# A change to a kernel

A Trainium2 kernel in raw Bass. Each change is traced through the code before it is run; then its result is given, and at the end why.

## The inputs

From the reference program:

~~~python
D_MODEL = 2048
BATCH = 1
SEQ = 256
DEPTH = 1
D_RNN = 2048
N_RNN_BLOCKS = 8
RNN_BLOCK = D_RNN // N_RNN_BLOCKS
CONV_WIDTH = 4
LRU_C = 8.0
N_Q_HEADS = 32
N_KV_HEADS = 4
HEAD_DIM = 64
Q_GROUP = N_Q_HEADS // N_KV_HEADS
WINDOW = 128
ATTN_BLOCK = 128
ROPE_THETA = 10000.0
D_FF = 4 * D_MODEL
RMS_EPS = 1e-6
NEG_INF = -1e30
IN_SPLITS = (D_RNN, D_RNN, N_Q_HEADS * HEAD_DIM, N_KV_HEADS * HEAD_DIM, N_KV_HEADS * HEAD_DIM, D_MODEL, D_MODEL)
IN_OFFSETS = tuple(int(o) for o in np.cumsum(IN_SPLITS)[:-1])
D_IN = int(sum(IN_SPLITS))
ATT_HEADS = 8
ATT_QK_DIM = 64
ATT_V_DIM = 2 * ATT_QK_DIM
D_ATT = ATT_HEADS * ATT_V_DIM
D_ATT_QK = ATT_HEADS * 2 * ATT_QK_DIM
Q_BLOCK = 128
D_SSM = D_MODEL // 2
SSM_GROUP = 16
SSM_GROUPS = D_SSM // SSM_GROUP
SSM_STATE = 64
DT_MIN = 1e-3
DT_MAX = 1e-1
IN_SIZES = (D_ATT_QK, D_ATT_QK, D_ATT, D_ATT, D_SSM, D_SSM, D_MODEL, D_MODEL)
N_IN = sum(IN_SIZES)
_drawn_inputs = setup_inputs
def setup_inputs(seed=0):
    out = dict(first_inputs(seed))
    for name, value in second_inputs(seed + 1).items():
        if name != "x":
            out[name + "_2"] = value
    return out
def setup_inputs(seed=0):
    import zlib
    import numpy as np
    out = dict(_drawn_inputs(seed))
    spreads = {}
    factors = {'b_rg_a': 8.0,
     'b_rg_x': 8.0,
     'attn_sinks': 3.726,
     'ln_gain_2': 8.0,
     'q_norm_gain_2': 8.0,
     'k_norm_gain_2': 8.0,
     'lambda_q1_2': 8.0,
     'lambda_k1_2': 8.0,
     'lambda_q2_2': 64.0,
     'lambda_k2_2': 64.0,
     'subln_gain_2': 64.0,
     'ssm_lambda_re_2': 64.0,
     'ssm_lambda_im_2': 64.0,
     'ssm_log_dt_2': 64.0,
     'ssm_b_re_2': 64.0,
     'ssm_b_im_2': 64.0,
     'ssm_c_re_2': 64.0,
     'ssm_c_im_2': 64.0,
     'ssm_d_2': 7.525,
     'w_glu_2': 3.001,
     'b_glu_2': 64.0}
    for name, (base, spread) in spreads.items():
        noise = np.random.default_rng([zlib.crc32(name.encode()), seed]).standard_normal(out[name].shape)
        drawn = base * np.exp(spread * noise) if base else spread * noise
        out[name] = __import__('jax').numpy.asarray(drawn.astype(out[name].dtype))
    for name, factor in factors.items():
        out[name] = (out[name] * factor).astype(out[name].dtype)
    return out
~~~

## The kernel

This version passes the check below. Parts that the changes do not touch are left out, as marked.

~~~python
from contextlib import ExitStack, contextmanager
import numpy as np
import concourse.bass as bass
from concourse import mybir
P = 128
F32 = mybir.dt.float32
F32R = mybir.dt.float32r
I32 = mybir.dt.int32
ALU = mybir.AluOpType
ACT = mybir.ActivationFunctionType
AX = mybir.AxisListType
ds = bass.ds
SEQ, D, DFF = 256, 2048, 8192
TT = SEQ // P
KT = D // P
NC = 512
QPC = NC // P
RING = 4
LEAD = RING - 1
NH = D // NC
# ... lines 21 to 32 left out
        self.eng, self.sem, self.base, self.n, self.at, self.per = eng, sem, 0, 0, None, 0
    def mark(self, ins):
        ins.then_inc(self.sem, 1)
        self.n += 1
        return ins
# ... lines 38 to 47 left out
        self.at, self.per, self.n = i, per, 0
# ... lines 49 to 51 left out
        self.at, self.n = None, 0
FIRST_ROWS = [("norm_mix_pre", 16), ("conv_w", 64), ("conv_b", 16), ("b_rg_a", 16), ("b_rg_x", 16)]
SECOND_ROWS = [("lru_lambda", 16), ("norm_mlp_pre", 16), ("ln_gain_2", 16), ("ssm_d_2", 8), ("b_glu_2", 8),
               ("ssm_lambda_re_2", 32), ("ssm_lambda_im_2", 32)]
def columns(rows):
    at, out = 0, {}
# ... lines 58 to 62 left out
COL1, COL2 = columns(FIRST_ROWS), columns(SECOND_ROWS)
def griffin_block_then_ssm_block(nc, a, inv_freq, out):
    with ExitStack() as ctx:
        def sb(name, shape, dt=F32):
# ... lines 67 to 73 left out
        def sem(name):
            return ctx.enter_context(nc.semaphore(name))
# ... lines 76 to 78 left out
        h_hi = sb("h_hi", [P, KT, SEQ], F32R)
        h_lo = sb("h_lo", [P, KT, SEQ], F32R)
        slab_dg, slab_dgr = two_views("slab_dg", [P, 2 * KT, SEQ])
        slab_d, slab_g = slab_dg[:, 0:KT, :], slab_dg[:, KT:2 * KT, :]
# ... lines 83 to 87 left out
        stg = sb("stg", [P, TT, NC])
        tmp = sb("tmp", [P, TT, NC])
        tmp2 = sb("tmp2", [P, TT, NC])
        pt1 = sb("pt1", [P, P])
        pt2 = sb("pt2", [P, P])
        ident = sb("ident", [P, P])
        cosb = sb("cosb", [P, TT, 32])
        sinb = sb("sinb", [P, TT, 32])
# ... lines 96 to 99 left out
        v_tok = sb("v_tok", [P, TT, SEQ])
        sinks = sb("sinks", [P, 32])
        mask = sb("mask", [P, 3 * P])
        ssq = sb("ssq", [P, TT, NH])
# ... lines 104 to 121 left out
        acc = [ps(f"acc{n}", [P, 2 * NC]) for n in range(2)]
        tps = ps("tps", [P, 2 * NC])
        side = [ps(f"side{n}", [P, NC]) for n in range(2)]
        raw_landed = [sem(f"raw_landed{s}") for s in range(RING)]
        acc_free = [sem(f"acc_free{n}") for n in range(2)]
        hi_ready, lo_ready, pe_used = sem("hi_ready"), sem("lo_ready"), sem("pe_used")
        stg_ready, tps_ready, tps_hi = sem("stg_ready"), sem("tps_ready"), sem("tps_hi")
        tps_free = sem("tps_free")
        x_landed, rows_landed, side_landed = sem("x_landed"), sem("rows_landed"), sem("side_landed")
        post_landed, lam_landed, b_landed = sem("post_landed"), sem("lam_landed"), sem("b_landed")
        out_landed = sem("out_landed")
        ident_ready, pt_ready, cols_ready = sem("ident_ready"), sem("pt_ready"), sem("cols_ready")
        mask_ready, mask2_ready, v_ready = sem("mask_ready"), sem("mask2_ready"), sem("v_ready")
        ang_ready, sin_ready, lam_exp = sem("ang_ready"), sem("sin_ready"), sem("lam_exp")
        e_lam_ready, lam_ready = sem("e_lam_ready"), sem("lam_ready")
        a_chain, v_chain, g_chain = sem("a_chain"), sem("v_chain"), sem("g_chain")
        sq_ready, ms_ready, rstd_ready = sem("sq_ready"), sem("ms_ready"), sem("rstd_ready")
        x_new, row_ready, row_copied = sem("x_new"), sem("row_ready"), sem("row_copied")
        sc_ready, sc_read, neg_ready = sem("sc_ready"), sem("sc_read"), sem("neg_ready")
        exp_ready, pt_done, pt_copied = sem("exp_ready"), sem("pt_done"), sem("pt_copied")
        pv_done, att_out = sem("pv_done"), sem("att_out")
# ... lines 143 to 149 stand in the diff
        b_copied, c_ready, c_turned = sem("b_copied"), sem("c_ready"), sem("c_turned")
        c_copied = sem("c_copied")
# ... lines 152 to 162 left out
        w_in, w_up, w_down = a["w_in"][0], a["w_mlp_up"][0], a["w_mlp_down"][0]
# ... lines 164 to 166 left out
        o_k = 3 * D
# ... lines 168 to 172 left out
        S = KT // 2
        K8 = 8
        PAIR = S + K8 // 2
        U_KV, U_QX = 0, 1
        U_YR = U_QX + 2 * NH
# ... lines 178 to 180 left out
        U_END = U_MLP + 8 * NH
        U_U = U_END
        U_ZS = U_U + 2
        U_Q = U_ZS + 2
        U_GLU = U_Q + 8
# ... lines 186 to 188 left out
        G_U, G_ZS, G_Q, G_GLU = U_U * S, U_ZS * S, U_Q * S, U_GLU * S
# ... lines 190 to 192 left out
        T_K, T_QX = NH, NH + 1
        T_MIX = T_QX + 2 * NH
        T_MLP_IN = T_MIX + NH
        T_MLP = T_MLP_IN + NH
        T_N2 = T_MLP + 4 * NH
        T_A = T_N2 + NH
        T_B = T_A + 2 * NH
        H_X, H_ATT, H_MIX, H_MLP_IN, H_MLP = 0, NH, 2 * NH, 3 * NH, 4 * NH
# ... lines 201 to 229 left out
        def span(i, stride, const, n=1):
            return slice(const, const + n) if i is None else ds(i * stride + const, n)
        block = ctx.enter_context(nc.Block())
        @block.sync
# ... lines 234 to 252 stand in the diff
                src = weights[k0 * P:(k0 + 2) * P, col]
                sp.dma_start(raw[:, s % RING, :, :], src.rearrange("(t p) n -> p t n", p=P)).then_inc(raw_landed[s % RING], 16)
            def unit(weights, col, g0, k_tiles=KT, k0=0):
                for s in range(k_tiles // 2):
# ... lines 257 to 263 stand in the diff
            with sp.Fori(1, 3) as i:
                for j in range(2):
                    unit(w_in, ds(past(i, 2 * NC, o_yr + j * NC), NC), past(i, 2 * S, (U_YR + j) * S))
            with sp.Fori(1, NH + 1) as i:
# ... lines 268 to 303 left out
        def _(pool):
# ... lines 305 to 332 left out
            for n in range(5):
                pool.wait_ge(ms_ready, n + 1)
                pool.tensor_tensor(small[:, 6:8], small[:, 4:6], neg_half[:, 0:2], ALU.pow).then_inc(rstd_ready, 1)
# ... lines 336 to 342 stand in the diff
                            for b in range(2):
# ... lines 344 to 349 left out
                    pool.dma_start(slab_f[:, 0:8, :].rearrange("p k c -> p (k c)"),
                                   a["norm_mix_post"].broadcast_to([P, D])).then_inc(post_landed, 16)
                    pool.dma_start(slab_f[:, 8:16, :].rearrange("p k c -> p (k c)"),
                                   a["norm_mlp_post"].broadcast_to([P, D])).then_inc(post_landed, 16)
# ... lines 354 to 394 left out
        x_tok = slab_i[:, :, :].rearrange("p (t k) c -> p t (k c)", t=TT)
        e_tok = slab_e[:, :, :].rearrange("p (t k) c -> p t (k c)", t=TT)
# ... lines 397 to 404 left out
        rstd, half_rstd = small[:, 6:8], small[:, 10:12]
        row = t_low
        def tok(bank):
            return bank[:, :].rearrange("p (t n) -> p t n", t=TT)
        def feat(bank):
            return bank[:, :].rearrange("p (k c) -> p k c", c=SEQ)
        def x_bank(c, b):
            if c % 2 == 0:
                return tps[:, b * SEQ:(b + 1) * SEQ]
            return side[b // 2][:, b % 2 * SEQ:(b % 2 + 1) * SEQ]
# ... lines 415 to 424 left out
        def _(act):
            chain = Chain(act, a_chain)
            def settle():
                act.wait_ge(ident_ready, 1)
            def split_hi(i, stride, const, j):
                act.wait_ge(raw_landed[j % RING], lin(i, stride // RING * 16, 16 * ((const + j) // RING + 1)))
                if i is not None or const + j >= RING:
                    act.wait_ge(pe_used, lin(i, stride, const + j - LEAD))
                nc.scalar.activation(w_hi[:, j % RING], raw[:, j % RING], ACT.Copy).then_inc(hi_ready, 1)
            def steps(i, stride, const, hooks=None, subgroups=S, start=0):
                for j in range(start, subgroups):
                    split_hi(i, stride, const, j + LEAD)
                    for f in (hooks or {}).get(j, []):
                        f()
            def unit_over(i, stride, const):
                act.wait_ge(pe_used, lin(i, stride, const + S))
            def evac_hi(dest, t_index, scale=1.0):
                act.wait_ge(tps_ready, t_index)
                settle()
                if isinstance(scale, float):
                    nc.scalar.activation(dest, feat(tps), ACT.Copy, scale=scale).then_inc(tps_hi, 1)
                    return
                for b in range(QPC):
# ... lines 448 to 475 stand in the diff
                nc.scalar.activation(pi2[:, 1, :], pi2[:, 0, :], ACT.Sin, scale=0.5).then_inc(sin_ready, 1)
            def exponentials():
                act.wait_ge(lam_exp, 1)
# ... lines 479 to 491 stand in the diff
                    settle()
                    nc.scalar.activation(k_c[:, :].unsqueeze(1), k_t[:, span(i, 1, c), :], ACT.Copy)
                    nc.scalar.activation(q_c, feat(tps), ACT.Copy).then_inc(tps_free, 1)
                def exps(h):
# ... lines 496 to 499 left out
                    nc.scalar.activation(prob[h % 2][:, 0:P], prob[h % 2][:, 0:P], ACT.Exp, bias=att[:, h, 2:3],
                                         accum_out=att[:, h, 4:5])
                    nc.scalar.activation(prob[h % 2][:, P:], prob[h % 2][:, P:], ACT.Exp, bias=att[:, h, 3:4],
                                         accum_out=att[:, h, 5:6]).then_inc(exp_ready, 1)
                def pt_copy(h):
# ... lines 505 to 507 left out
                    nc.scalar.activation(prob_t[h % 2], tps[:, 0:3 * P], ACT.Copy).then_inc(pt_copied, 1)
# ... lines 509 to 512 left out
                    places.append(((at + TURN_AFTER[units] + 1) // 2, lambda h=h: pt_copy(h)))
# ... lines 514 to 538 stand in the diff
                nc.scalar.activation(slab_er[:, c * QPC:(c + 1) * QPC, :], a4, ACT.Copy).then_inc(y_hi_ready, 1)
            for c in range(NH):
                u = U_YR + c
                def gates():
# ... lines 543 to 548 left out
                    for m in range(QPC):
                        ins = nc.scalar.activation(i4[:, m, :], side[m // 2][:, m % 2 * SEQ:(m % 2 + 1) * SEQ], ACT.Tanh,
                                                   scale=0.5, bias=half_b[:, KT + c * QPC + m:KT + c * QPC + m + 1])
# ... lines 552 to 566 left out
                if c:
# ... lines 568 to 576 stand in the diff
                steps(i, 4 * S, u * S, hooks)
                if n % 2 == 0:
                    unit_over(i, 4 * S, u * S)
                    if n == 2:
# ... lines 581 to 587 stand in the diff
            with act.Fori(0, NH - 1) as i:
# ... lines 589 to 593 left out
            for c in range(NH):
                u = U_OUT + c
                steps(None, 0, u * S, {3: [lambda: mix_high(None, NH - 1)]} if c == 0 else None)
                unit_over(None, 0, u * S)
                for t in range(TT):
# ... lines 599 to 617 stand in the diff
            act.wait_ge(rstd_ready, 3)
            with act.Fori(0, NH) as f:
                for n in range(8):
# ... lines 621 to 623 left out
                    if n < 4:
                        unit_over(f, 8 * S, (U_MLP + n) * S)
                        act.wait_ge(stg_ready, f * 4 + (T_MLP + n))
                        for t in range(TT):
                            ins = nc.scalar.activation(tmp[:, t, :], tok(acc[(U_MLP + n) % 2])[:, t, :], ACT.Relu,
                                                       scale=rstd[:, t:t + 1])
# ... lines 630 to 632 left out
            for t in range(TT):
                ins = nc.scalar.activation(slab_h[:, 8 * t:8 * t + 8, :].rearrange("p k c -> p (k c)"), e_tok[:, t, :], ACT.Square,
                                           accum_out=ssq[:, t, 0:1])
            ins.then_inc(sq_ready, 1)
# ... lines 637 to 641 left out
            ln_gain = pt2[:, COL2["ln_gain_2"]:COL2["ln_gain_2"] + KT]
            for c in range(NH):
                if c >= 2:
                    steps(None, 0, G_U, None, c - 1, start=c - 2)
# ... lines 646 to 653 stand in the diff
                act.wait_ge(z_ready, c + 1)
                nc.scalar.activation(tmp[:, :, :], stg[:, :, :], ACT.Tanh, scale=0.5).then_inc(tanh_ready, 1)
            def ks(i, c):
                settle()
                for j in range(4):
                    ins = nc.scalar.activation(k_round[:, j, :], t_row, ACT.Identity,
                                               scale=s5p[:, 7, span(i, 8, 4 * c + j)], bias=c_round)
# ... lines 661 to 681 left out
            def c_copy(i, c):
                act.wait_ge(c_turned, lin(i, 2, c + 1))
                nc.scalar.activation(c_t[:, 0, :], tps[:, 2 * P:3 * P], ACT.Copy)
                nc.scalar.activation(c_t[:, 1:3, :], tps[:, 2 * P:4 * P].rearrange("p (n c) -> p n c", n=2), ACT.Copy,
                                     scale=-1.0).then_inc(c_copied, 1)
# ... lines 687 to 798 left out
        def _(dve):
            chain = Chain(dve, v_chain)
            V = nc.vector
            def split_lo(i, stride, const, j):
                dve.wait_ge(hi_ready, lin(i, stride, const + j + 1))
                V.tensor_tensor(w_lo[:, j % RING], raw[:, j % RING], w_hi[:, j % RING].bitcast(F32), ALU.subtract)\
                    .then_inc(lo_ready, 1)
            def steps(i, stride, const, hooks=None, subgroups=S, start=0):
                for j in range(start, subgroups):
                    split_lo(i, stride, const, j + LEAD)
                    for f in (hooks or {}).get(j, []):
                        f()
            def unit_over(i, stride, const):
                dve.wait_ge(pe_used, lin(i, stride, const + S))
            def evac_lo(hi, lo, hi_index, scale=1.0):
                dve.wait_ge(tps_hi, hi_index)
                if isinstance(scale, float):
                    V.scalar_tensor_tensor(lo, feat(tps), scale, hi.bitcast(F32), ALU.mult, ALU.subtract)\
                        .then_inc(tps_free, 1)
                    return
                for b in range(QPC):
                    ins = V.scalar_tensor_tensor(lo[:, b, :], tps[:, b * SEQ:(b + 1) * SEQ], scale[:, b:b + 1],
                                                 hi[:, b, :].bitcast(F32), ALU.mult, ALU.subtract)
                ins.then_inc(tps_free, 1)
            def mean_square(columns, sq_index):
                dve.wait_ge(sq_ready, sq_index)
                if columns > 1:
                    chain.link(V.tensor_reduce(small[:, 8:10], ssq[:, :, 0:columns], AX.X, ALU.add))
                    src = small[:, 8:10]
                else:
                    src = ssq[:, :, 0]
                V.tensor_scalar(small[:, 4:6], src, 1.0 / D, EPS, ALU.mult, ALU.add).then_inc(ms_ready, 1)
            def reduce_angle(x, k, r):
                chain.link(V.tensor_scalar(k, x, 1.0 / TWO_PI, ROUND, ALU.mult, ALU.add))
                chain.link(V.tensor_scalar(k, k, ROUND, None, ALU.subtract))
                chain.link(V.scalar_tensor_tensor(r, k, -PI_A, x, ALU.mult, ALU.add))
# ... lines 835 to 850 stand in the diff
                chain.link(V.tensor_scalar(lru[:, 2, :], lam, -1.0, None, ALU.mult))
                chain.link(V.tensor_tensor(lru[:, 0, :], lam, lru[:, 2, :], ALU.max))
                dve.wait_ge(side_landed, 64)
# ... lines 854 to 860 left out
                chain.mark(V.tensor_scalar(half_b[:, :], pt1[:, COL1["b_rg_a"]:COL1["b_rg_a"] + 32], 0.5, None, ALU.mult))
                reduce_angle(pi2[:, 2, :], pi2[:, 3, :], pi2[:, 0, :]).then_inc(ang_ready, 1)
            def cosines_and_lambda():
                dve.wait_ge(sin_ready, 1)
# ... lines 865 to 870 stand in the diff
                log_dt = s5p[:, 10:12, :].rearrange("p a t -> p (a t)").rearrange("p (t h) -> p t h", h=2)
# ... lines 872 to 885 left out
            def softplus():
# ... lines 887 to 901 left out
            def rotate(bank, heads, t, dest, twice):
# ... lines 903 to 909 left out
                for d in dest:
                    chain.mark(V.tensor_tensor(d[:, :, 0, :], xc[:, :, 0, :], xs[:, :, 1, :], ALU.subtract))
                    ins = V.tensor_tensor(d[:, :, 1, :], xc[:, :, 1, :], xs[:, :, 0, :], ALU.add)
# ... lines 913 to 920 stand in the diff
                ins = rotate(tok(acc[0]), 4, t, [both[:, :, e] for e in range(2)], t == TT - 1)
            ins.then_inc(stg_ready, 1)
            dve.wait_ge(stg_ready, T_K + 1)
            dve.sem_inc(acc_free[0], 1)
            def rotate_q(i, c):
                unit_over(i, 2 * S, (U_QX + 2 * c) * S)
                if i is None:
                    dve.wait_ge(tps_ready, T_K + 1)
# ... lines 929 to 934 left out
            def attention(i, c, units):
# ... lines 936 to 946 left out
                def finish(h):
# ... lines 948 to 951 left out
                    if h == 0:
                        dve.wait_ge(tps_ready, lin(i, 2, 2 * c + T_QX + 1))
# ... lines 954 to 957 left out
                    ins.then_inc(att_out if h < 7 else stg_ready, 1)
                places = []
                for h in range(8):
                    at = SCORES_AT[units][h]
# ... lines 962 to 967 stand in the diff
            steps(None, 0, U_QX * S)
            rotate_q(None, 0)
            with dve.Fori(0, NH - 1) as i:
# ... lines 971 to 981 stand in the diff
            def conv(c, taps):
                dve.wait_ge(acc_free[0], c + 2)
                chain.wait()
                for k in taps:
# ... lines 986 to 998 left out
                        chain.wait()
# ... lines 1000 to 1006 stand in the diff
                at = slice(c * QPC, (c + 1) * QPC)
                dve.wait_ge(y_hi_ready, c + 1)
                chain.mark(V.tensor_tensor(slab_ir[:, at, :], a4, slab_er[:, at, :].bitcast(F32), ALU.subtract))
            for c in range(NH):
# ... lines 1011 to 1031 left out
                             5: conv_b, 6: [states]}
                else:
# ... lines 1034 to 1039 stand in the diff
                u = U_MIX + 4 * c + n
                steps(i, 4 * S, u * S, hooks)
                if n % 2:
                    unit_over(i, 4 * S, u * S)
                    dve.wait_ge(acc_free[(u - 1) % 2], lin(i, 2, (u - 1) // 2 + 1))
                    V.scalar_tensor_tensor((tmp2 if n == 1 else tmp)[:, :, :], tmp[:, :, :], 1.0, tok(acc[u % 2]),
                                           ALU.add, ALU.mult).then_inc(acc_free[u % 2], 1)
                if n == 3:
                    dve.wait_ge(acc_free[u % 2], lin(i, 2, u // 2 + 1))
                    dve.wait_ge(tps_ready, lin(i, 1, T_MIX + c))
# ... lines 1050 to 1062 left out
            for c in range(NH):
# ... lines 1064 to 1066 left out
                dve.wait_ge(sq_ready, c + 2)
                dve.wait_ge(post_landed, 48)
                V.tensor_tensor(e_tok[:, :, at], tok(acc[u % 2]), post[:, 0:1, at].broadcast_to([P, TT, NC]), ALU.mult)\
                    .then_inc(acc_free[u % 2], 1)
            def residual(c, scaled):
                at = slice(c * NC, (c + 1) * NC)
                for t in range(TT):
# ... lines 1074 to 1086 stand in the diff
            dve.wait_ge(rstd_ready, 2)
            mlp_gain = pt2[:, COL2["norm_mlp_pre"]:COL2["norm_mlp_pre"] + KT]
            for c in range(NH):
                residual(c, e_tok)
# ... lines 1091 to 1094 left out
            dve.sem_inc(stg_ready, NH)
            dve.wait_ge(x_new, 4)
# ... lines 1097 to 1160 left out
            def b_bar():
# ... lines 1162 to 1173 left out
                V.memset(v_tok[:, 0, :], 0.0).then_inc(t_ready, 1)
            for c in range(NH):
                if c >= 2:
                    steps(None, 0, G_U, None, c - 1, start=c - 2)
                x_low(c, H_N2, ln_gain)
            mean_square(NH, 8)
            steps(None, 0, G_U, {4: [s5_angles]}, start=2)
# ... lines 1181 to 1187 stand in the diff
                V.tensor_tensor(u_feat[:, c * QPC:(c + 1) * QPC, :], feat(acc[(U_U + c) % 2]), rows, ALU.mult)\
                    .then_inc(acc_free[(U_U + c) % 2], 1)
            def z_out(c):
# ... lines 1191 to 1193 left out
                V.tensor_tensor(xc4, feat(acc[(U_ZS + c) % 2]), rows, ALU.mult).then_inc(z_ready, 1)
                dve.wait_ge(z_ready, c + 1)
                dve.sem_inc(acc_free[(U_ZS + c) % 2], 1)
# ... lines 1197 to 1380 left out
        def _(pe):
            T = nc.tensor
            def unit(i, g_stride, g0, u_stride, u, hi, lo, by_feature=False, hooks=None, before=None, k_tiles=KT):
                par = u % 2
                hooks, before = hooks or {}, before or {}
                if i is not None or u >= 2:
                    pe.wait_ge(acc_free[par], lin(i, u_stride // 2, u // 2))
                for s in range(k_tiles // 2):
                    for f in before.get(s, []):
                        f()
                    pe.wait_ge(lo_ready, lin(i, g_stride, g0 + s + 1))
                    for e in range(2):
                        k = 2 * s + e
                        first, last = k == 0, k == k_tiles - 1
                        wh, wl = w_hi[:, s % RING, e, :], w_lo[:, s % RING, e, :]
                        if by_feature:
                            for m in range(QPC):
                                o = acc[par][:, m * SEQ:(m + 1) * SEQ]
                                c = slice(m * P, (m + 1) * P)
                                T.matmul(o, wh[:, c], hi[:, k, :], start=first and m % 2 == 0, stop=False,
                                         skip_group_check=True)
                                T.matmul(o, wh[:, c], lo[:, k, :], start=False, stop=False, skip_group_check=True)
                                ins = T.matmul(o, wl[:, c], hi[:, k, :], start=False, stop=last, skip_group_check=True)
                        else:
                            for t in range(TT):
                                o = acc[par][:, t * NC:(t + 1) * NC]
                                c = slice(t * P, (t + 1) * P)
                                T.matmul(o, hi[:, k, c], wh, start=first, stop=False)
                                T.matmul(o, hi[:, k, c], wl, start=False, stop=False)
                                ins = T.matmul(o, lo[:, k, c], wh, start=False, stop=last)
                        if e == 1:
                            ins.then_inc(pe_used, 1)
                        for f in hooks.get(k, []):
                            f()
            def turn(i, stride, t_index, blocks=QPC):
                pe.wait_ge(stg_ready, lin(i, stride, t_index + 1))
                if i is not None or t_index:
                    pe.wait_ge(tps_free, lin(i, stride, t_index))
                for t in range(TT):
                    for b in range(blocks):
# ... lines 1421 to 1435 stand in the diff
                                          x_tok[:, t, c * NC + b * P:c * NC + (b + 1) * P], ident[:, :])
                ins.then_inc(tps_ready, 1)
            pe.wait_ge(ident_ready, 1)
            pe.wait_ge(rows_landed, 16 * (len(FIRST_ROWS) + len(SECOND_ROWS)))
# ... lines 1440 to 1447 stand in the diff
                        pe.wait_ge(tps_free, lin(i, 2, 2 * c + T_QX + 1))
# ... lines 1449 to 1462 left out
                def by_v(h):
# ... lines 1464 to 1471 left out
                    T.matmul(tps[:, at + 64:at + P], pt[:, 2 * P:3 * P], v[1], start=False, stop=True).then_inc(pv_done, 1)
                places = [(2, lambda: turn(i, 2, T_QX + 2 * c))]
                for h in range(8):
                    at = SCORES_AT[units][h]
                    places.append((at, lambda h=h: scores(h)))
# ... lines 1477 to 1483 stand in the diff
                beside_xr, beside_q = attention(i, 0, 2)
                beside_q.setdefault(KT - 2, []).append(lambda: turn(i, 2, T_QX + 1))
                unit(i, 2 * S, (U_QX + 1) * S, 2, U_QX + 1, h_hi, h_lo, by_feature=True, hooks=beside_xr)
# ... lines 1487 to 1515 left out
            for c in range(NH):
                unit(None, 0, (U_OUT + c) * S, 0, U_OUT + c, slab_dr, slab_gr,
                     hooks={5: [lambda: turn(None, 0, T_MIX + NH - 1)]} if c == 0 else None,
                     before={6: [lambda: pe.wait_ge(tps_free, T_MIX + NH)]} if c == 0 else None)
            for c in range(NH):
                turn_x(c, T_MLP_IN, 0)
            pe.wait_ge(tps_free, T_MLP_IN + NH)
            with pe.Fori(0, NH) as f:
                for n in range(8):
                    hooks = {5: [lambda c=n - 1: turn(f, 4, T_MLP + c)]} if 1 <= n <= 4 else None
                    before = {6: [lambda: pe.wait_ge(tps_free, f * 4 + (T_MLP + 4))]} if n == 4 else None
                    hi, lo = (h_hi, h_lo) if n < 4 else (slab_dr, slab_gr)
# ... lines 1528 to 1545 stand in the diff
            def turn_b(i, c):
# ... lines 1547 to 1658 left out
~~~

## The check

Each version is built for the chip and then run in the instruction-level simulator with its race detector on. The run must end, and the outputs must be finite and agree with the reference within bounds. A version can fail by a data race, a semaphore race, a deadlock, NaN or inf, wrong values, a read of memory that it has not written, or a refusal by the build. The simulator fills memory that was never written with NaN and refuses most reads of bytes that still belong to an earlier tile.

## Change 1, to the kernel above

~~~diff
--- before.py
+++ after.py
@@ -143,7 +143,7 @@
         rgw_landed = [sem(f"rgw_landed{n}") for n in range(2)]
         conv_ready, rg_done, w_ready = sem("conv_ready"), sem("rg_done"), sem("w_ready")
         d_ready, root_ready, y_ready = sem("d_ready"), sem("root_ready"), sem("y_ready")
-        y_hi_ready = sem("y_hi_ready")
+        y_hi_ready, gelu_ready = sem("y_hi_ready"), sem("gelu_ready")
         z_ready, tanh_ready, zs_ready = sem("z_ready"), sem("tanh_ready"), sem("zs_ready")
         s5_ang, s5_trig, t_ready = sem("s5_ang"), sem("s5_trig"), sem("t_ready")
         u_tile_ready, b_ready, b_turned = sem("u_tile_ready"), sem("b_ready"), sem("b_turned")
@@ -234,19 +234,6 @@
         def _(sp):
             x_in = a["x"][0].rearrange("(t p) d -> p t d", p=P)
             x_view = slab_i[:, :, :].rearrange("p (t k) c -> p t (k c)", t=TT)
-            sp.dma_start(x_view, x_in).then_inc(x_landed, 16)
-            for rows, tile in ((FIRST_ROWS, 0), (SECOND_ROWS, 1)):
-                at = 0
-                for name, n in rows:
-                    src = a[name]
-                    if name == "conv_w":
-                        src = src[0].rearrange("w (r c) -> (w r) c", c=P)
-                    elif len(src.shape) == 3:
-                        src = src[0].rearrange("(r g) s -> r (g s)", g=2)
-                    else:
-                        src = src[0].rearrange("(r c) -> r c", c=P)
-                    sp.dma_start(stg[at:at + n, tile, 0:P], src).then_inc(rows_landed, 16)
-                    at += n
             def load(weights, col, k0, g, s):
                 if not isinstance(g, int) or g >= RING:
                     sp.wait_ge(lo_ready, g - LEAD)
@@ -257,7 +244,13 @@
                     load(weights, col, k0 + 2 * s, g0 + s, s)
             def past(i, stride, const):
                 return i * stride + (const - stride)
-            unit(w_in, slice(o_k, o_k + NC), U_KV * S)
+            for c in range(NH):
+                at = slice(c * NC, (c + 1) * NC)
+                sp.dma_start(x_view[:, :, at], x_in[:, :, at]).then_inc(x_landed, 16)
+                if c < LEAD:
+                    load(w_in, slice(o_k, o_k + NC), 2 * c, U_KV * S + c, c)
+            for s in range(LEAD, S):
+                load(w_in, slice(o_k, o_k + NC), 2 * s, U_KV * S + s, s)
             with sp.Fori(1, NH + 1) as i:
                 unit(w_in, ds(past(i, NC, o_q), NC), past(i, 2 * S, U_QX * S))
                 unit(w_in, ds(past(i, NC, o_xr), NC), past(i, 2 * S, (U_QX + 1) * S))
@@ -336,7 +329,7 @@
                 if n == 0:
                     for c in range(NH):
                         if c == 1:
-                            pool.wait_ge(stg_ready, NH)
+                            pool.wait_ge(tps_ready, NH)
                         if c >= 2:
                             pool.wait_ge(rg_done, c - 1)
                         for g, name in enumerate(("w_rg_a", "w_rg_x")):
@@ -448,28 +441,37 @@
                     ins = nc.scalar.activation(dest[:, b, :], tps[:, b * SEQ:(b + 1) * SEQ], ACT.Copy,
                                                scale=scale[:, b:b + 1])
                 ins.then_inc(tps_hi, 1)
-            act.wait_ge(x_landed, 16)
-            for t in range(TT):
-                ins = nc.scalar.activation(slab_d[:, 8 * t:8 * t + 8, :].rearrange("p k c -> p (k c)"), x_tok[:, t, :], ACT.Square,
-                                           accum_out=ssq[:, t, 0:1])
-            ins.then_inc(sq_ready, 1)
+            for rows, tile in ((FIRST_ROWS, 0), (SECOND_ROWS, 1)):
+                at = 0
+                for name, n in rows:
+                    src = a[name]
+                    if name == "conv_w":
+                        src = src[0].rearrange("w (r c) -> (w r) c", c=P)
+                    elif len(src.shape) == 3:
+                        src = src[0].rearrange("(r g) s -> r (g s)", g=2)
+                    else:
+                        src = src[0].rearrange("(r c) -> r c", c=P)
+                    act.dma_start(stg[at:at + n, tile, 0:P], src).then_inc(rows_landed, 16)
+                    at += n
             act.wait_ge(pt_ready, 1)
             nc.scalar.activation(pt1[:, :], tps[:, 0:P], ACT.Copy)
             nc.scalar.activation(pt2[:, :], tps[:, P:2 * P], ACT.Copy).then_inc(cols_ready, 1)
-            def h_chunk(c, t0, col):
-                if c:
-                    act.wait_ge(tps_ready, t0 + c)
+            def x_high(c, t0, col):
+                act.wait_ge(tps_ready, t0 + c + 1)
+                for b in range(QPC):
+                    at = c * QPC + b
+                    ins = nc.scalar.activation(h_hi[:, at, :], x_bank(c, b), ACT.Copy, scale=col[:, at:at + 1])
+                ins.then_inc(tps_hi, 1)
+            def x_squares(c, first_x):
+                if first_x is None:
+                    act.wait_ge(x_landed, 16 * NH)
+                else:
+                    act.wait_ge(x_new, first_x + c + 1)
                 for t in range(TT):
-                    ins = nc.scalar.activation(stg[:, t, :], x_tok[:, t, c * NC:(c + 1) * NC], ACT.Copy,
-                                               scale=rstd[:, t:t + 1])
-                ins.then_inc(stg_ready, 1)
-                evac_hi(h_hi[:, c * QPC:(c + 1) * QPC, :], t0 + c + 1, col[:, c * QPC:(c + 1) * QPC])
-            def first_unit(t0, const, col, hooks=None):
-                for c in range(NH):
-                    if c >= 2:
-                        steps(None, 0, const, hooks, c - 1, start=c - 2)
-                    h_chunk(c, t0, col)
-                steps(None, 0, const, hooks, start=2)
+                    ins = nc.scalar.activation(e_tok[:, t, c * NC:(c + 1) * NC], x_tok[:, t, c * NC:(c + 1) * NC],
+                                               ACT.Square, accum_out=ssq[:, t, c:c + 1])
+                if c == NH - 1:
+                    ins.then_inc(sq_ready, 1)
             def rotary_sines():
                 act.wait_ge(ang_ready, 1)
                 nc.scalar.activation(sinb[:, :, :], pi2[:, 0, :], ACT.Sin)
@@ -479,13 +481,26 @@
                 nc.scalar.activation(lam4[:, 2:4], lam4[:, 0:2], ACT.Exp)
                 nc.scalar.activation(s5p[:, 2, :], s5p[:, 9, :], ACT.Exp).then_inc(lam_exp, 1)
                 nc.scalar.activation(lru[:, 1, :], lru[:, 0, :], ACT.Exp, scale=-1.0).then_inc(e_lam_ready, 1)
-            for j in range(LEAD):
-                split_hi(None, 0, 0, j)
+            def row_copy(index):
+                act.wait_ge(row_ready, index)
+                nc.scalar.activation(row[:, :], side[0][:, 0:SEQ], ACT.Copy).then_inc(row_copied, 1)
+            mix_gain = pt1[:, COL1["norm_mix_pre"]:COL1["norm_mix_pre"] + KT]
+            x_high(0, 0, mix_gain)
+            split_hi(None, 0, 0, 0)
+            split_hi(None, 0, 0, 1)
+            x_high(1, 0, mix_gain)
+            split_hi(None, 0, 0, 2)
+            hooks = {0: [lambda: x_squares(0, None), lambda: x_squares(1, None)], 1: [lambda: x_squares(2, None), lambda: x_squares(3, None)],
+                     4: [rotary_sines], 5: [exponentials]}
+            for c in range(2, NH):
+                x_high(c, 0, mix_gain)
+                steps(None, 0, U_KV * S, hooks, c - 1, start=c - 2)
+            steps(None, 0, U_KV * S, hooks, start=2)
+            unit_over(None, 0, U_KV * S)
             act.wait_ge(rstd_ready, 1)
-            first_unit(0, U_KV * S, pt1[:, COL1["norm_mix_pre"]:COL1["norm_mix_pre"] + KT],
-                       {3: [rotary_sines], 5: [exponentials]})
-            unit_over(None, 0, U_KV * S)
-            nc.scalar.activation(v_tok[:, :, :], tok(acc[0])[:, :, SEQ:2 * SEQ], ACT.Copy).then_inc(v_ready, 1)
+            for t in range(TT):
+                ins = nc.scalar.activation(v_tok[:, t, :], tok(acc[0])[:, t, SEQ:2 * SEQ], ACT.Copy, scale=rstd[:, t:t + 1])
+            ins.then_inc(v_ready, 1)
             def attention(i, c, units):
                 def q_copy():
                     act.wait_ge(tps_ready, lin(i, 2, 2 * c + T_QX + 1))
@@ -514,25 +529,19 @@
                 return placed(places, S, units)
             def y_att_high(i, c):
                 evac_hi(slab_fr[:, span(i, QPC, QPC * c, QPC), :], lin(i, 2, 2 * c + T_QX + 2))
-            def xr_out(i, c):
-                unit_over(i, 2 * S, (U_QX + 1 + 2 * c) * S)
-                settle()
-                nc.scalar.activation(slab_d[:, span(i, QPC, QPC * c, QPC), :], feat(acc[0]), ACT.Copy).then_inc(acc_free[0], 1)
             def k_copy():
                 act.wait_ge(tps_ready, T_K + 1)
                 nc.scalar.activation(k_t[:, :, :], feat(tps), ACT.Copy).then_inc(tps_free, 1)
-            steps(None, 0, U_QX * S, {5: [k_copy]})
+            steps(None, 0, U_QX * S, {3: [lambda: row_copy(1)], 5: [k_copy]})
             with act.Fori(0, NH - 1) as i:
                 (beside_xr, beside_q), _ = attention(i, 0, 2)
                 steps(i, 2 * S, (U_QX + 1) * S, beside_xr)
-                beside_q[0] = [lambda: xr_out(i, 0)] + beside_q.get(0, [])
                 beside_q.setdefault(S - 1, []).append(lambda: y_att_high(i, 0))
                 steps(i, 2 * S, (U_QX + 2) * S, beside_q)
             (beside_xr,), late = attention(None, NH - 1, 1)
             steps(None, 0, (U_QX + 2 * NH - 1) * S, beside_xr)
             for f in late:
                 f()
-            xr_out(None, NH - 1)
             y_att_high(None, NH - 1)
             def y_high(c):
                 act.wait_ge(y_ready, 2 * c + 2)
@@ -568,9 +577,9 @@
                     steps(None, 0, u * S, {0: [lambda: y_high(c - 1)], 2: [gates], 3: [decays], 4: [root]})
                 else:
                     steps(None, 0, u * S, {4: [gates], 5: [decays, root]})
-                unit_over(None, 0, u * S)
-                nc.scalar.activation(slab_d[:, c * QPC:(c + 1) * QPC, :], feat(acc[u % 2]), ACT.Gelu_apprx_tanh)\
-                    .then_inc(acc_free[u % 2], 1)
+                act.wait_ge(acc_free[u % 2], u // 2 + 1)
+                at = slice(c * QPC, (c + 1) * QPC)
+                nc.scalar.activation(slab_d[:, at, :], slab_d[:, at, :], ACT.Gelu_apprx_tanh).then_inc(gelu_ready, 1)
             y_high(NH - 1)
             def mix_unit(i, c, n, hooks=None):
                 u = U_MIX + 4 * c + n
@@ -581,7 +590,9 @@
                         act.wait_ge(acc_free[(u - 1) % 2], lin(i, 2, (u - 1) // 2 + 1))
                     else:
                         act.wait_ge(stg_ready, lin(i, 1, T_MIX + c))
-                    nc.scalar.activation(tmp[:, :, :], tok(acc[u % 2]), ACT.Tanh, scale=0.5).then_inc(acc_free[u % 2], 1)
+                    for t in range(TT):
+                        ins = nc.scalar.activation(tmp[:, t, :], tok(acc[u % 2])[:, t, :], ACT.Tanh, scale=half_rstd[:, t:t + 1])
+                    ins.then_inc(acc_free[u % 2], 1)
             def mix_high(i, c):
                 evac_hi(slab_dr[:, span(i, QPC, QPC * c, QPC), :], lin(i, 1, T_MIX + c + 1), 0.5)
             mix_unit(None, 0, 0)
@@ -599,19 +610,6 @@
                     ins = nc.scalar.activation((tmp, tmp2)[c % 2][:, t, :], tok(acc[u % 2])[:, t, :], ACT.Square,
                                                accum_out=ssq[:, t, c:c + 1])
                 ins.then_inc(sq_ready, 1)
-            def x_high(c, t0, col):
-                act.wait_ge(tps_ready, t0 + c + 1)
-                for b in range(QPC):
-                    at = c * QPC + b
-                    ins = nc.scalar.activation(h_hi[:, at, :], x_bank(c, b), ACT.Copy, scale=col[:, at:at + 1])
-                ins.then_inc(tps_hi, 1)
-            def x_squares(c, first_x):
-                act.wait_ge(x_new, first_x + c + 1)
-                for t in range(TT):
-                    ins = nc.scalar.activation(e_tok[:, t, c * NC:(c + 1) * NC], x_tok[:, t, c * NC:(c + 1) * NC],
-                                               ACT.Square, accum_out=ssq[:, t, c:c + 1])
-                if c == NH - 1:
-                    ins.then_inc(sq_ready, 1)
             for c in range(NH):
                 x_high(c, T_MLP_IN, pt2[:, COL2["norm_mlp_pre"]:COL2["norm_mlp_pre"] + KT])
                 x_squares(c, 0)
@@ -646,8 +644,7 @@
                 x_high(c, T_N2, ln_gain)
                 x_squares(c, NH)
             steps(None, 0, G_U, start=2)
-            act.wait_ge(row_ready, 1)
-            nc.scalar.activation(row[:, :], side[0][:, 0:SEQ], ACT.Copy).then_inc(row_copied, 1)
+            row_copy(2)
             steps(None, 0, G_U + S, {1: [s5_trig_]})
             for c in range(2):
                 steps(None, 0, G_ZS + c * S)
@@ -835,16 +832,13 @@
                 chain.link(V.scalar_tensor_tensor(r, k, -PI_B, r, ALU.mult, ALU.add))
                 chain.link(V.scalar_tensor_tensor(r, k, -PI_C, r, ALU.mult, ALU.add))
                 return V.tensor_scalar(r, r, SAFE_PI, -SAFE_PI, ALU.min, ALU.max)
-            mean_square(1, 1)
-            for j in range(LEAD):
-                split_lo(None, 0, 0, j)
-            def first_unit(hi_index, const, col, hooks=None):
-                for c in range(NH):
-                    if c >= 2:
-                        steps(None, 0, const, hooks, c - 1, start=c - 2)
-                    at = slice(c * QPC, (c + 1) * QPC)
-                    evac_lo(h_hi[:, at, :], h_lo[:, at, :], hi_index + c, col[:, at])
-                steps(None, 0, const, hooks, start=2)
+            def x_low(c, hi_index, col):
+                dve.wait_ge(tps_hi, hi_index + c + 1)
+                for b in range(QPC):
+                    at = c * QPC + b
+                    ins = V.scalar_tensor_tensor(h_lo[:, at, :], x_bank(c, b), col[:, at:at + 1],
+                                                 h_hi[:, at, :].bitcast(F32), ALU.mult, ALU.subtract)
+                ins.then_inc(tps_free, 1)
             def rotary_angles():
                 dve.wait_ge(cols_ready, 1)
                 lam = pt2[:, COL2["lru_lambda"]:COL2["lru_lambda"] + KT]
@@ -865,6 +859,11 @@
                 chain.link(V.tensor_tensor(pi2[:, 4, :], pi2[:, 1, :], pi2[:, 1, :], ALU.mult))
                 chain.link(V.tensor_scalar(cosb[:, :, :].rearrange("p t f -> p (t f)"), pi2[:, 4, :], -2.0, 1.0,
                                            ALU.mult, ALU.add))
+                dve.wait_ge(rstd_ready, 1)
+                chain.mark(V.tensor_scalar(half_rstd, rstd, 0.5, None, ALU.mult))
+                for t in range(TT):
+                    for b in (cosb, sinb):
+                        chain.mark(V.tensor_scalar(b[:, t, :], b[:, t, :], rstd[:, t:t + 1], None, ALU.mult))
                 dve.wait_ge(lam_landed, 160)
                 chain.mark(V.tensor_scalar(half_glu[:, :], pt2[:, COL2["b_glu_2"]:COL2["b_glu_2"] + 8], 0.5, None, ALU.mult))
                 chain.mark(V.tensor_scalar(sub_gain[:, :], sub_gain[:, :], 0.5 * (1.0 - 0.2), None, ALU.mult))
@@ -913,8 +912,19 @@
                     if d is not dest[-1] or not twice:
                         chain.mark(ins)
                 return ins
-            first_unit(H_X + 1, U_KV * S, pt1[:, COL1["norm_mix_pre"]:COL1["norm_mix_pre"] + KT],
-                       {3: [rotary_angles], 4: [cosines_and_lambda], 6: [softplus]})
+            mix_gain = pt1[:, COL1["norm_mix_pre"]:COL1["norm_mix_pre"] + KT]
+            dve.wait_ge(cols_ready, 1)
+            x_low(0, H_X, mix_gain)
+            split_lo(None, 0, 0, 0)
+            split_lo(None, 0, 0, 1)
+            x_low(1, H_X, mix_gain)
+            split_lo(None, 0, 0, 2)
+            hooks = {2: [lambda: mean_square(NH, 1)], 3: [rotary_angles], 5: [cosines_and_lambda], 6: [softplus]}
+            for c in range(2, NH):
+                x_low(c, H_X, mix_gain)
+                steps(None, 0, U_KV * S, hooks, c - 1, start=c - 2)
+            steps(None, 0, U_KV * S, hooks, start=2)
+            dve.sem_inc(stg_ready, NH)
             dve.wait_ge(v_ready, 1)
             for t in range(TT):
                 both = stg[:, t, :].rearrange("p (h e u f) -> p h e u f", e=2, u=2, f=32)
@@ -962,6 +972,12 @@
                     places.append(((at + 1) // 2, lambda h=h: soft(h)))
                     places.append(((at + BY_V_AFTER[units] + 1) // 2, lambda h=h: finish(h)))
                 return placed(places, S, units)
+            def xr_out(i, c):
+                unit_over(i, 2 * S, (U_QX + 1 + 2 * c) * S)
+                rows_ = row[:, :].unsqueeze(1).broadcast_to([P, QPC, SEQ])
+                if i is not None:
+                    dve.wait_ge(row_copied, 1)
+                V.tensor_tensor(slab_d[:, span(i, QPC, QPC * c, QPC), :], feat(acc[0]), rows_, ALU.mult).then_inc(acc_free[0], 1)
             def y_att_low(i, c):
                 at = span(i, QPC, QPC * c, QPC)
                 evac_lo(slab_fr[:, at, :], slab_hr[:, at, :], lin(i, 1, H_ATT + c + 1))
@@ -971,11 +987,13 @@
                 with chain.loop(i, NH - 1, 39):
                     (beside_xr, beside_q), _ = attention(i, 0, 2)
                     steps(i, 2 * S, (U_QX + 1) * S, beside_xr)
+                    beside_q[0] = [lambda: xr_out(i, 0)] + beside_q.get(0, [])
                     beside_q.setdefault(S - 1, []).append(lambda: y_att_low(i, 0))
                     steps(i, 2 * S, (U_QX + 2) * S, beside_q)
                     rotate_q(i, 1)
             (beside_xr,), late = attention(None, NH - 1, 1)
             steps(None, 0, (U_QX + 2 * NH - 1) * S, beside_xr)
+            xr_out(None, NH - 1)
             for f in late:
                 f()
             y_att_low(None, NH - 1)
@@ -1000,7 +1018,7 @@
                     else:
                         ins.then_inc(conv_ready, 1)
             def y_product(c):
-                dve.wait_ge(acc_free[(U_YR + c) % 2], (U_YR + c) // 2 + 1)
+                dve.wait_ge(gelu_ready, c + 1)
                 dve.wait_ge(y_ready, 2 * c + 1)
                 V.tensor_tensor(a4, slab_d[:, c * QPC:(c + 1) * QPC, :], rec4, ALU.mult).then_inc(y_ready, 1)
             def y_low(c):
@@ -1034,6 +1052,10 @@
                     hooks = {0: [lambda: conv(0, (3, 2))], 1: [lambda: conv(0, (1, 0))], 5: [decay], 6: conv_a,
                              7: conv_b + [states]}
                 steps(None, 0, (U_YR + c) * S, hooks)
+                u = U_YR + c
+                unit_over(None, 0, u * S)
+                rows_ = row[:, :].unsqueeze(1).broadcast_to([P, QPC, SEQ])
+                V.tensor_tensor(slab_d[:, c * QPC:(c + 1) * QPC, :], feat(acc[u % 2]), rows_, ALU.mult).then_inc(acc_free[u % 2], 1)
             y_product(NH - 1)
             y_low(NH - 1)
             def mix_unit(i, c, n, hooks=None):
@@ -1074,13 +1096,6 @@
                     ins = V.scalar_tensor_tensor(x_tok[:, t, at], scaled[:, t, at], rstd[:, t:t + 1], x_tok[:, t, at],
                                                  ALU.mult, ALU.add)
                 ins.then_inc(x_new, 1)
-            def x_low(c, hi_index, col):
-                dve.wait_ge(tps_hi, hi_index + c + 1)
-                for b in range(QPC):
-                    at = c * QPC + b
-                    ins = V.scalar_tensor_tensor(h_lo[:, at, :], x_bank(c, b), col[:, at:at + 1],
-                                                 h_hi[:, at, :].bitcast(F32), ALU.mult, ALU.subtract)
-                ins.then_inc(tps_free, 1)
             dve.wait_ge(acc_free[0], U_MLP // 2 + 1)
             dve.wait_ge(acc_free[1], U_MLP // 2)
             mean_square(NH, 5)
@@ -1181,7 +1196,7 @@
             dve.wait_ge(rstd_ready, 5)
             V.tensor_scalar(half_rstd, rstd, 0.5, None, ALU.mult)
             dve.sem_inc(stg_ready, NH)
-            dve.wait_ge(row_copied, 1)
+            dve.wait_ge(row_copied, 2)
             rows = row[:, :].unsqueeze(1).broadcast_to([P, QPC, SEQ])
             def u_out(c):
                 unit_over(None, 0, G_U + c * S)
@@ -1421,15 +1436,13 @@
                         ins = T.transpose(tps[:, b * SEQ + t * P:b * SEQ + (t + 1) * P], stg[:, t, b * P:(b + 1) * P],
                                           ident[:, :])
                 ins.then_inc(tps_ready, 1)
-            def chunks_as_they_come(t0):
-                def of(c):
-                    pe.wait_ge(tps_free, t0 + c + 1)
-                    if c < NH - 1:
-                        turn(None, 0, t0 + c + 1)
-                return {2 * c: [lambda c=c: of(c)] for c in range(NH)}
             def turn_x(c, t0, first_x):
-                pe.wait_ge(x_new, first_x + c + 1)
-                pe.wait_ge(tps_free, t0 + max(c - 1, 0))
+                if first_x is None:
+                    pe.wait_ge(x_landed, 16 * NH if c == NH - 1 else 16 * (c + 1))
+                else:
+                    pe.wait_ge(x_new, first_x + c + 1)
+                if t0 or c >= 2:
+                    pe.wait_ge(tps_free, t0 + max(c - 1, 0))
                 for t in range(TT):
                     for b in range(QPC):
                         ins = T.transpose(x_bank(c, b)[:, t * P:(t + 1) * P],
@@ -1440,8 +1453,19 @@
             T.transpose(tps[:, 0:P], stg[:, 0, 0:P], ident[:, :])
             T.transpose(tps[:, P:2 * P], stg[:, 1, 0:P], ident[:, :]).then_inc(pt_ready, 1)
             pe.wait_ge(cols_ready, 1)
-            turn(None, 0, 0)
-            unit(None, 0, U_KV * S, 0, U_KV, h_hi, h_lo, before=chunks_as_they_come(0))
+            def x_as_it_comes(c, t0, first_x):
+                pe.wait_ge(tps_free, t0 + c + 1)
+                if c < NH - 2:
+                    turn_x(c + 2, t0, first_x)
+            def rstd_row(index):
+                pe.wait_ge(rstd_ready, index)
+                for t in range(TT):
+                    ins = T.matmul(side[0][:, t * P:(t + 1) * P], rstd[:, t:t + 1].broadcast_to([P, P]), ident[:, :],
+                                   start=True, stop=True)
+                ins.then_inc(row_ready, 1)
+            for c in range(2):
+                turn_x(c, 0, None)
+            unit(None, 0, U_KV * S, 0, U_KV, h_hi, h_lo, before={4 * c // 2: [lambda c=c: x_as_it_comes(c, 0, None)] for c in range(NH)})
             def attention(i, c, units):
                 def scores(h):
                     if h == 0:
@@ -1477,7 +1501,7 @@
                     places.append((min(at + TURN_AFTER[units], units * KT - 1), lambda h=h: turn_p(h)))
                     places.append((min(at + BY_V_AFTER[units], units * KT - 1), lambda h=h: by_v(h)))
                 return placed(places, KT, units)[0]
-            unit(None, 0, U_QX * S, 0, U_QX, h_hi, h_lo, hooks={9: [lambda: turn(None, 0, T_K)]})
+            unit(None, 0, U_QX * S, 0, U_QX, h_hi, h_lo, hooks={5: [lambda: rstd_row(1)], 9: [lambda: turn(None, 0, T_K)]})
             pe.wait_ge(tps_free, T_K + 1)
             pe.wait_ge(mask_ready, 1)
             with pe.Fori(0, NH - 1) as i:
@@ -1528,18 +1552,8 @@
                     unit(f, 8 * S, (U_MLP + n) * S, 8, U_MLP + n, hi, lo, hooks=hooks, before=before)
             for c in range(2):
                 turn_x(c, T_N2, NH)
-            def x_as_it_comes(c):
-                pe.wait_ge(tps_free, T_N2 + c + 1)
-                if c < NH - 2:
-                    turn_x(c + 2, T_N2, NH)
-            def rstd_row():
-                pe.wait_ge(rstd_ready, 5)
-                for t in range(TT):
-                    ins = T.matmul(side[0][:, t * P:(t + 1) * P], rstd[:, t:t + 1].broadcast_to([P, P]), ident[:, :],
-                                   start=True, stop=True)
-                ins.then_inc(row_ready, 1)
-            unit(None, 0, G_U, 0, U_U, h_hi, h_lo, by_feature=True, hooks={14: [rstd_row]},
-                 before={2 * c: [lambda c=c: x_as_it_comes(c)] for c in range(NH)})
+            unit(None, 0, G_U, 0, U_U, h_hi, h_lo, by_feature=True, hooks={14: [lambda: rstd_row(5)]},
+                 before={2 * c: [lambda c=c: x_as_it_comes(c, T_N2, NH)] for c in range(NH)})
             unit(None, 0, G_U + S, 0, U_U + 1, h_hi, h_lo, by_feature=True)
             for c in range(2):
                 unit(None, 0, G_ZS + c * S, 0, U_ZS + c, h_hi, h_lo, by_feature=True)
~~~

### Trace

1. The hunks in order.
 - Semaphore `gelu_ready` is new.
 - SP: the single x DMA becomes four column DMAs on `x_landed`, with the first weight loads between them. The row DMAs into `stg` leave SP.
 - Pool: `stg_ready, NH` becomes `tps_ready, NH`.
 - ACT: row DMAs are added. The squares go to `e_tok`, with `ssq` columns 0..3. `h_chunk` and `first_unit` go, `x_high`/`x_squares` move up with a `None` case, and `row_copy`, a scaled `v_tok` and the hook order are new. `xr_out` goes, Gelu runs in place on `slab_d`, the mix Tanh takes `half_rstd`, and `row_copy(2)` is used later.
 - DVE: `x_low` moves up, cos and sin are scaled by rstd, `stg_ready` gets +NH, `xr_out` and a yr multiply by `row` are added, and `row_copied` is waited to 2.
 - PE: `turn_x` gains `first_x is None`, with `x_landed` waits. `rstd_row(1)` and new `before` hooks are added.

2. Weight loads. `load(..., 2 * c, U_KV * S + c, c)` for c = 0, 1, 2 gives g = 0, 1, 2 and slots 0, 1, 2. The later loop gives s = 3..7. From g = 4 the guard waits `lo_ready >= g - 3`, so slot 0 is rewritten only after split 0. Each slot has its own `raw_landed`, and the loads cover k-tiles 0..15. Nothing is wrong here.

3. First-unit liveness. PE issues `turn_x(0)` into `tps` and `turn_x(1)` into the two `side` banks. At s=0 it waits `tps_free >= 1` and turns chunk 2 into `tps`. At s=2 it waits 2 and turns chunk 3 into `side`, at s=4 it waits 3, and at s=6 it waits 4. ACT does x_high 0, splits 0 and 1, x_high 1, split 2, x_high 2, step 0 (split 3), x_high 3, step 1 (split 4). DVE mirrors that. PE units s=0 and s=1 need `lo_ready` 1 and 2, both made before x_high 3, so `turn_x(3)` is reached. No cycle appears.

4. Is the gain `pt1` read stale by `x_high(0)` on the same ACT queue? PE waits `cols_ready` before `turn_x(0)`, and ACT waits for that turn's `tps_ready`; DVE waits `cols_ready` itself. Both reads are ordered.

5. Statistics. ACT step 0 runs squares 0 and 1, step 1 squares 2 and 3, then `sq_ready` = 1. DVE takes `mean_square(NH, 1)` at step 2 and Pool gives `rstd_ready` 1. At DVE step 3 come the angles, at ACT step 4 the sines, at DVE step 5 the cosines and the multiplication by rstd. ACT's exponentials at step 5 wait for `lam_exp`, whose producer lies in DVE's omitted lambda lines. The visible order is forward.

6. Counts. `dve.sem_inc(stg_ready, NH)` brings 4, and the K rotation makes 5 = `T_K + 1`, as `turn(None, 0, T_K)` asks. `tps_free` stands at 4 after four `x_low`, as that turn asks, and `k_copy` makes 5. These counts agree with the unchanged constants.

7. Side bank 0. `rstd_row(1)` at k=5 of the next unit writes it after PE has waited `tps_free` 4, so `x_low(3)` has finished reading. `row_copy(1)` precedes `k_copy` on ACT, and PE waits `tps_free >= T_K + 1` before the attention loop's scores. The Trainium skill calls the ACT queue strict FIFO, so the copy precedes the next writer. The row's PE-to-ACT edge is `row_ready`.

8. `xr_out` on DVE. The xr units have even u, hence bank pair `acc[0]`. `unit_over` waits for all eight subgroups, and `row_copied` is waited in the loop and holds for the last call. It posts `acc_free[0]`, and `conv` waits `acc_free[0] >= c + 2` before reading `slab_d`. For yr, DVE posts `acc_free[u % 2]` after the multiply, ACT waits `u // 2 + 1` before Gelu, and `y_product` waits `gelu_ready >= c + 1`. Each hand-over has a wait.

9. Values. h now lacks rstd. V gets it in `v_tok`, K and Q through cos and sin, xr and yr through `row`, and the visible mix gate through `half_rstd`. Each named projection regains its factor once. Whether `row = t_low` is reused in between is not printed.

10. Now the x loads: `sp.dma_start(x_view[:, :, at], x_in[:, :, at]).then_inc(x_landed, 16)` runs for c = 0..3 with no SP wait between issues, since the interleaved loads have g < 4. All four transfers can be in flight on one semaphore. PE waits `16 * NH if c == NH - 1 else 16 * (c + 1)`, that is 16, 32, 48, 64. Does 16 mean chunk 0 has landed?

11. Each DMA adds its 16 in parts as its engines finish. The skill page "DMA: Bandwidth & Descriptors" says that completion is not FIFO per issuing engine, and that with two transfers in flight on one semaphore a threshold for the earlier can be met by the later's early completions; it asks for one semaphore per in-flight slot. So increments of chunk 1, 2 or 3 can help meet 16, and likewise for 32 and 48. Only 64, the total, is unambiguous.

12. Does another line close it? Before `turn_x(0)` PE waits `ident_ready`, the full `rows_landed` (16 times the number of row DMAs) and `cols_ready`. The rows are now on the ACT queue and imply nothing about SP's x transfers. ACT's wait for `16 * NH` comes only in `x_squares`, after chunks 0 to 2 went through `x_high`. `raw_landed` does not help `turn_x(0)` either: ACT waits for it first in split 0, after `x_high(0)`. The old code waited for 16 from one single DMA, and the ring uses one semaphore per slot, so neither had this form. `turn_x(0)` can read `x_tok` columns 0..511 before they land.

13. Weighing. Liveness, counts, bank hand-overs and scaling hold on the printed lines. The first fault met is PE's `x_landed` wait for 16 at the start, with 32 and 48 behind it: a threshold that several unordered increments can satisfy. A data race on the chunk is its consequence, but the ambiguous wait is the primary defect, so a semaphore race is the expected report. Some doubt remains over whether the checker treats increments from one issuing queue as ordered.

Verdict before the run: it fails with a semaphore race (chance of passing: 21 in 100).

### Result

The version failed with a semaphore race.

~~~text
SemaphoreRace: PE (I-7671) waits for semaphore $113 x_landed >= 16, which can be met by SP (I-52) (incremented it to 16) and also by SP (I-58) (incremented it to 64): on hardware the wait may pass after either.
~~~

## Trying a fix

Steps 10 to 12 found this fault: PE's wait for `x_landed >= 16` can be met by SP (I-52) or by SP (I-58), which reaches 64. Each chunk in flight needs its own semaphore, and the PE and ACT waits must name it.

~~~diff
--- before.py
+++ after.py
@@ -128,5 +128,6 @@
         stg_ready, tps_ready, tps_hi = sem("stg_ready"), sem("tps_ready"), sem("tps_hi")
         tps_free = sem("tps_free")
-        x_landed, rows_landed, side_landed = sem("x_landed"), sem("rows_landed"), sem("side_landed")
+        x_landed = [sem(f"x_landed{c}") for c in range(NH)]
+        rows_landed, side_landed = sem("rows_landed"), sem("side_landed")
         post_landed, lam_landed, b_landed = sem("post_landed"), sem("lam_landed"), sem("b_landed")
         out_landed = sem("out_landed")
@@ -247,5 +248,5 @@
             for c in range(NH):
                 at = slice(c * NC, (c + 1) * NC)
-                sp.dma_start(x_view[:, :, at], x_in[:, :, at]).then_inc(x_landed, 16)
+                sp.dma_start(x_view[:, :, at], x_in[:, :, at]).then_inc(x_landed[c], 16)
                 if c < LEAD:
                     load(w_in, slice(o_k, o_k + NC), 2 * c, U_KV * S + c, c)
@@ -465,5 +466,5 @@
             def x_squares(c, first_x):
                 if first_x is None:
-                    act.wait_ge(x_landed, 16 * NH)
+                    act.wait_ge(x_landed[c], 16)
                 else:
                     act.wait_ge(x_new, first_x + c + 1)
@@ -1439,5 +1440,5 @@
             def turn_x(c, t0, first_x):
                 if first_x is None:
-                    pe.wait_ge(x_landed, 16 * NH if c == NH - 1 else 16 * (c + 1))
+                    pe.wait_ge(x_landed[c], 16)
                 else:
                     pe.wait_ge(x_new, first_x + c + 1)
~~~

Each `x_landed[c]` receives 16 from one DMA only, so 16 means that exactly the columns read by `turn_x(c)` or `x_squares(c, None)` have landed. No other count moves. Three semaphores are added, and a left-out use of the scalar name would break the build. Likely further risks are a left-out use of `t_low` while it holds `row`, and the changed Pool wait on `tps_ready`. A pass is more likely than not. Chance of passing: 73 in 100.

The patched version passed the check.

The run confirms that one semaphore per x copy clears the check; the patched version was not run on a chip. It cures the fault: each wait for 16 now has one copy behind it. The split copies and interleaved weight loads stay, at the price of three more semaphores. ACT's old total of `16 * NH` was already unambiguous; its edit follows from the new names, and no run tested it alone. The try says that each chunk in flight needs its own semaphore; that holds only where a consumer starts before all four copies have landed. A PE wait for the full 64 before `turn_x(0)` would be unambiguous too, but PE would then start on no chunk before all had landed; no run tested it.

## Why change 1 failed

The rule comes from the Trainium skill's page on DMA: each engine's completion adds its own part, completion is not FIFO per issuing engine, and two DMAs in flight on one semaphore can together fill an earlier threshold. Before the change a single x DMA posted to `x_landed`, so its 16 was the total.

On a chip PE could transpose x columns that have not landed. The skill page reports stale partitions from this pattern on trn2.

The trace in hindsight. The first verdict was right, and the fix's forecast of a likely pass held. Steps 10 and 11 decided the case, and step 12 rightly found that the waits on rows, identity and columns order nothing about x.

The result settles the doubt in step 13: the checker does not treat the increments of DMAs issued from one queue, with no wait between them, as ordered.

Step 5 rested partly on the omitted producer of `lam_exp`, and step 9 left the reuse of `row` open. The patched version's pass supports both in the simulator, since the patch leaves those lines unchanged.

To carry over. When one DMA is split into several that stay in flight together, check every wait on their shared semaphore: on it only the full total identifies landed data, so a consumer of a single piece can wait for that total, or that piece can have its own semaphore to wait on.
